# A change to a kernel

A Trainium2 kernel in raw Bass. Each change is traced through the code before it is run; then its result is given, and at the end why.

## The inputs

From the reference program:

~~~python
D_MODEL = 1024
BATCH = 1
SEQ = 512
DEPTH = 1
CHUNK = 64
LEFT_CHUNKS = 8
HEAD_DIM = 64
N_HEADS_A = 8
N_HEADS_B = 8
WIDTH_A = N_HEADS_A * HEAD_DIM
WIDTH_B = N_HEADS_B * HEAD_DIM
MAX_REL = 128
N_REL = 2 * MAX_REL + 1
QUERY_BLOCK = 128
D_FF = 2816
CONV_WIDTH = 3
IN_WIDTH = 3 * WIDTH_A + 3 * WIDTH_B + 2 * D_MODEL
EPS = 1e-6
PLE_DIM = 256
HG_HEADS = 4
HG_DK = 128
HG_DV = 128
HG_KW = HG_HEADS * HG_DK
HG_VW = HG_HEADS * HG_DV
HG_CHUNK = 64
FOX_HEADS = 8
FOX_DH = 64
FOX_W = FOX_HEADS * FOX_DH
FOX_BLOCK = 128
D_FF_2 = ((-(-8 * D_MODEL // 3) + 255) // 256) * 256
OFF_HG_Q = 0
OFF_HG_F = OFF_HG_Q + HG_KW
OFF_HG_I = OFF_HG_F + HG_KW
OFF_HG_G = OFF_HG_I + HG_VW
OFF_FOX_Q = OFF_HG_G + HG_VW
OFF_FOX_K = OFF_FOX_Q + FOX_W
OFF_FOX_V = OFF_FOX_K + FOX_W
OFF_FOX_F = OFF_FOX_V + FOX_W
OFF_GATE = OFF_FOX_F + FOX_HEADS
IN_COLS = OFF_GATE + 2 * D_MODEL
_drawn_inputs = setup_inputs
def setup_inputs(seed=0):
    out = dict(first_inputs(seed))
    for name, value in second_inputs(seed + 1).items():
        if name != "x":
            out[name + "_2"] = value
    return out
def setup_inputs(seed=0):
    import zlib
    import numpy as np
    out = dict(_drawn_inputs(seed))
    spreads = {}
    factors = {'norm1_g': 5.031,
     'q_norm_g': 8.0,
     'k_norm_g': 8.0,
     'rel_bias': 4.553,
     'norm2_g': 3.615,
     'ffn_conv_b': 7.32,
     'norm_mix_g_2': 6.45,
     'hg_lb_logits_2': 8.0,
     'hg_onorm_g_2': 8.0,
     'fox_q_norm_g_2': 21.637,
     'fox_k_norm_g_2': 8.0,
     'norm_ffn_g_2': 18.077,
     'norm_ple_g_2': 64.0,
     'p_2': 2.67,
     'w_ple_gate_2': 3.974,
     'w_ple_proj_2': 2.673}
    for name, (base, spread) in spreads.items():
        noise = np.random.default_rng([zlib.crc32(name.encode()), seed]).standard_normal(out[name].shape)
        drawn = base * np.exp(spread * noise) if base else spread * noise
        out[name] = __import__('jax').numpy.asarray(drawn.astype(out[name].dtype))
    for name, factor in factors.items():
        out[name] = (out[name] * factor).astype(out[name].dtype)
    return out
~~~

## The kernel

This version passes the check below. Parts that the changes do not touch are left out, as marked.

~~~python
import concourse.bass as bass
from concourse import mybir
from contextlib import ExitStack
F32 = mybir.dt.float32
F32R = mybir.dt.float32r
U32 = mybir.dt.uint32
ALU = mybir.AluOpType
ACT = mybir.ActivationFunctionType
AX = mybir.AxisListType
P = 128
S = 512
TB = S // P
D = 1024
DC = D // P
FF = 2816
FC = FF // P
NH = 8
HD = 64
HH = 4
CH = 64
NREL = 257
EPS = 1e-6
NEG = -1e30
SPLIT_SLOTS = 8
# ... lines 25 to 30 stand in the diff
PHASES = [Phase(*a) for a in (
# ... lines 32 to 38 stand in the diff
_slot = _group = 0
# ... lines 40 to 43 left out
    PH[_p.name] = _p
# ... lines 45 to 58 left out
def previous_group(name, g):
    if g:
        return name, g - 1
    i = PHASES.index(PH[name])
# ... lines 63 to 144 stand in the diff
        use[key] = (bank, count[bank])
        count[bank] += 1
    for x in SCHEDULE:
        if x[0] == "start":
            for j in range(4, 8):
# ... lines 150 to 178 stand in the diff
            for h in range(HH):
                take(("kt", h), 4 + h)
# ... lines 181 to 197 left out
USE = bank_uses()
def two_block_kernel(nc, a, out):
    ctx = ExitStack()
    with ctx:
# ... lines 202 to 204 left out
        at = [base]
        def place(name, shape, dt=F32, offset=None):
            n = 4
            for d in shape[1:]:
                n *= d
            if offset is None:
                offset = at[0]
                at[0] += n + (-n % 64)
            return nc.alloc_sbuf_tensor_at(name, shape, dt, offset=offset)
        xT = place("xT", [P, DC, S])
        h_hi = place("h_hi", [P, DC, S], F32R)
        h_lo = place("h_lo", [P, DC, S], F32R)
# ... lines 217 to 221 left out
        mean_h = place("mean_h", [P, P])
# ... lines 223 to 237 left out
        ctok = place("ctok", [P, TB, NH])
        decay = place("decay", [P, HH, NH])
        hstat = place("hstat", [P, TB, 3, HH])
# ... lines 241 to 246 stand in the diff
            return place(name, shape, dt, offset=U + kb * KB)
        work = [u(f"work{i}", 96 + 2 * i, [P, S]) for i in range(8)]
        sq_ring = [work[6], work[7]]
# ... lines 250 to 253 left out
        qk1 = {"qB": u("qB", 0, [P, 4, S]), "kB": u("kB", 8, [P, 4, S]), "qA": u("qA", 24, [P, 4, S]),
               "kA": u("kA", 32, [P, 4, S]), "fq": u("fq", 72, [P, 4, S]), "fk": u("fk", 80, [P, 4, S])}
# ... lines 256 to 259 left out
        yB = (u("yB_hi", 64, [P, 4, S], F32R), u("yB_lo", 72, [P, 4, S], F32R))
# ... lines 261 to 269 stand in the diff
        hq = u("hq", 0, [P, HH, S])
        hk = u("hk", 8, [P, HH, S])
        hb = u("hb", 16, [P, HH, S])
# ... lines 273 to 275 left out
        hE = u("hE", 48, [P, HH, S])
        hQ = u("hQ", 56, [P, HH, S])
        hK = u("hK", 64, [P, HH, S])
        state = u("state", 0, [P, NH, S])
# ... lines 280 to 286 stand in the diff
        pT_lo = u("pT_lo", 8, [P, 2, S], F32R)
        otok = u("otok", 32, [P, TB, D])
        ps = [ctx.enter_context(nc.psum_tensor(f"bank{i}", [P, S], F32)) for i in range(8)]
# ... lines 290 to 294 left out
        slot_used = sem("slot_used")
        tile_done = sem("tile_done")
        taken = {"a": sem("taken_act"), "d": sem("taken_dve")}
        act_seq, dve_seq, pool_seq = sem("act_seq"), sem("dve_seq"), sem("pool_seq")
        bank_free = {b: sem(f"bank_free{b}") for b in range(4, 8)}
# ... lines 300 to 307 left out
        sq_ready, sq_used = sem("sq_ready"), sem("sq_used")
        rstd_ready = sem("rstd_ready")
        hf_ready, hhi_ready, hlo_ready = sem("hf_ready"), sem("hhi_ready"), sem("hlo_ready")
        qkrs_ready = sem("qkrs_ready")
        qk_ready = {n: sem(f"{n}_ready") for n in ("qA", "kA", "fq", "fk")}
        A = {}
        for kind in "BAF":
# ... lines 315 to 317 left out
        mix_ready, mixhi_ready, mixlo_ready = sem("mix_ready"), sem("mixhi_ready"), sem("mixlo_ready")
        up_sem = {n: {k: sem(f"{n}_{k}") for k in (
            "first", "conv1", "conv2", "silu", "prod", "hi", "lo")} for n in ("up1", "up2")}
        hgs = {n: sem(f"hg_{n}") for n in (
            "lb", "lb_exp", "fg", "k", "log", "b", "diff", "exp", "Q", "K", "lev_done", "merged", "zero",
            "eb", "el", "kt_done", "kt", "u_done", "state", "o_done", "o_sq", "o_ms", "o_rs",
            "o_tok", "ot_done", "y", "yhi", "ylo", "scale", "kd")}
        ff = {n: sem(f"fox_{n}") for n in (
            "w_hi", "w_lo", "mm", "x", "e", "l", "logf", "cmm", "c", "ct", "ctsb", "row_mm", "rows")}
# ... lines 327 to 332 stand in the diff
            p = PH[name]
            if k == p.kc - 1:
# ... lines 335 to 340 left out
        def tile_taken(e, name, g, n):
            who = OWNER[name][n]
            e.wait_ge(taken[who], taken_before(name, g, who) + (OWNER[name][:n + 1].count(who)))
        def bank_wait(e, key):
            b, n = USE[key]
            if n:
                e.wait_ge(bank_free[b], n)
            return ps[b]
# ... lines 349 to 429 left out
        def _(e):
            seq = [0]
            def link(ins):
                seq[0] += 1
                ins.then_inc(pool_seq, 1)
                e.wait_ge(pool_seq, seq[0])
# ... lines 436 to 455 left out
            for x in SCHEDULE:
# ... lines 457 to 481 left out
                elif x[0] == "att" and x[1] == "B" and 0 <= x[2] - 1 < STEPS:
# ... lines 483 to 486 left out
                    e.tensor_tensor(w[:, 0:n], w[:, 0:n], after[i % 2][:, 0:n], ALU.mult).then_inc(A["B"]["p_ready"], 1)
                elif x[0] == "hg_decay":
# ... lines 489 to 495 stand in the diff
                    e.wait_ge(hgs["exp"], x[1] + 1)
                    if x[1]:
                        e.wait_ge(hgs["lev_done"], HH * x[1])
                    e.tensor_tensor(o_, k_, e_, ALU.mult).then_inc(hgs["K"], 1)
        def att_act(e, kind, i):
            a_, ring = A[kind], work[i % 4]
            n = (i // NH + 1) * P
            if i < STEPS and kind == "B":
# ... lines 504 to 507 left out
                e.activation(ring[:, 0:n], ring[:, 0:n], ACT.Sigmoid).then_inc(a_["beta_ready"], 1)
            elif i < STEPS:
                k = 0 if kind == "A" else 1
# ... lines 511 to 520 stand in the diff
                b, use = USE[("ot", kind, qb)]
# ... lines 522 to 574 left out
        def _(e):
            seq = [0]
            def link(ins):
                seq[0] += 1
                ins.then_inc(act_seq, 1)
                e.wait_ge(act_seq, seq[0])
            def hi(pos, s, name=None, g=None, k=None):
                r = pos % RAW_SLOTS
                e.wait_ge(raw_full[r], (s - pos) * (32 // RAW_SLOTS) + 32 * (pos // RAW_SLOTS + 1))
# ... lines 584 to 591 stand in the diff
                    e.wait_ge(sq_used, n - 1)
                e.activation(sq_ring[n % 2][:, :], src, ACT.Square).then_inc(sq_ready, 1)
            for x in SCHEDULE:
# ... lines 595 to 598 left out
                elif what == "slot":
                    _, name, g, k = x
                    s = PH[name].slot0 + g * PH[name].kc + k + SPLIT_SLOTS
                    if s < SLOTS:
                        hi(s, s, name, g, k)
# ... lines 604 to 611 stand in the diff
                        e.wait_ge(hf_ready, x[1] * DC + j + 1)
                        e.activation(h_hi[:, j, :], work[j % 2][:, :], ACT.Copy).then_inc(hhi_ready, 1)
                elif what == "take":
                    _, name, g = x
                    for n in range(4):
# ... lines 617 to 621 left out
                        elif name in ("qB", "kB", "qA", "kA", "fq", "fk"):
                            e.activation(qk1[name][:, n, :], ps[n][:, :], ACT.Copy,
                                         scale=HD ** -0.5 if name == "qB" else 1.0).then_inc(taken["a"], 1)
# ... lines 625 to 676 stand in the diff
                    e.wait_ge(hgs["kd"], 1)
                    e.activation(hK[:, :, :], hK[:, :, :], ACT.Exp).then_inc(hgs["el"], 1)
                elif what == "hg_kt":
                    for h in range(HH):
                        e.wait_ge(hgs["kt_done"], h + 1)
                        b, use = USE[("kt", h)]
# ... lines 683 to 688 stand in the diff
                        if pr:
                            e.wait_ge(hgs["o_ms"], pr)
                        e.activation(work[0][:, :], ps[b][:, :], ACT.Square).then_inc(hgs["o_sq"], 1)
# ... lines 692 to 706 left out
        def take_dve(e, name, g, link):
            for n in range(4):
# ... lines 709 to 712 left out
                if name in ("qB", "kB", "qA", "kA", "fq", "fk"):
                    e.tensor_scalar(qk1[name][:, n, :], ps[n][:, :], HD ** -0.5 if name == "qB" else 1.0, None,
                                    ALU.mult).then_inc(taken["d"], 1)
# ... lines 716 to 738 stand in the diff
                    e.tensor_tensor(xT[:, j, :], xT[:, j, :], t, ALU.add).then_inc(x_ready, 1)
            if name in ("branchA", "branchF"):
# ... lines 741 to 752 stand in the diff
                    e.wait_ge(a_["tr_done"], i - 3)
                b, use = USE[("sc", kind, i)]
# ... lines 755 to 769 left out
                else:
                    link(e.scalar_tensor_tensor(out=ring[:, 0:n], in0=ps[b][:, 0:n], scalar=ctok[:, qb, h:h + 1],
                                                in1=c_rows[:, h, 0:n], op0=ALU.add, op1=ALU.add))
# ... lines 773 to 793 stand in the diff
                if q:
                    e.wait_ge(a_["ot_done"], q)
# ... lines 796 to 800 left out
                else:
# ... lines 802 to 804 left out
# ... lines 805 to 811 stand in the diff
                b, use = USE[("ot", kind, q)]
# ... lines 813 to 851 left out
        def hg_dve(e, x, link):
            blocks = lambda t, w: t[:, :, :].rearrange("p h (n w) -> p (h n) w", w=w)
            if x[0] == "hg_decay":
# ... lines 855 to 859 left out
                tile_taken(e, "hf", 0, 3)
# ... lines 861 to 864 left out
                e.nop().then_inc(hgs["fg"], 1)
                e.wait_ge(hgs["log"], 1)
                for h in range(HH):
# ... lines 868 to 892 stand in the diff
                    o = hS[:, h, :].rearrange("p (n w) -> p n w", w=P)
                    mask = level_mask[:, lev:lev + 1, :].bitcast(U32).to_broadcast([P, TB, P])
# ... lines 895 to 938 left out
                    tile_taken(e, "hg", 0, 3)
# ... lines 940 to 948 left out
        def _(e):
            seq = [0]
            def link(ins):
                seq[0] += 1
                ins.then_inc(dve_seq, 1)
                e.wait_ge(dve_seq, seq[0])
            for x in SCHEDULE:
# ... lines 956 to 984 left out
                elif what == "norm":
# ... lines 986 to 993 left out
                    for j in range(DC):
                        if j + 1 < DC:
                            scaled(j + 1)
                        e.wait_ge(hhi_ready, x[1] * DC + j + 1)
                        e.tensor_tensor(h_lo[:, j, :], work[j % 2][:, :], h_hi[:, j, :].bitcast(F32), ALU.subtract).then_inc(hlo_ready, 1)
# ... lines 999 to 1034 stand in the diff
                    h = x[1]
# ... lines 1036 to 1038 left out
                elif what == "bias":
                    b, use = USE[x]
                    e.wait_ge(bias_mm, x[1] + 1)
# ... lines 1042 to 1048 stand in the diff
                        b, use = USE[("pT", c)]
# ... lines 1050 to 1061 left out
        def att_pe(e, kind, i):
            a_ = A[kind]
            qn, kn, vn, _ = kinds(kind)
            if i < STEPS:
                qb, h = divmod(i, NH)
                if i == 0:
# ... lines 1068 to 1071 left out
                    else:
                        e.wait_ge(qk_ready[qn], 4)
                        e.wait_ge(qk_ready[kn], 4)
                r = slice(64 * (h % 2), 64 * (h % 2) + 64)
# ... lines 1076 to 1089 stand in the diff
                    bank_wait(e, ("out", kind, qb))
# ... lines 1091 to 1094 left out
                e.wait_ge(bank_free[b], use + 1)
                for c in range(qb + 1):
# ... lines 1097 to 1103 stand in the diff
                e.wait_ge(a_["ot_ready"], q + 1)
# ... lines 1105 to 1108 left out
        def _(e):
# ... lines 1110 to 1121 left out
            def activations_ready(name, g, k):
                first = isinstance(g, int) and g == 0
                if not first:
                    return
                if name in norm_of and name in ("qB", "up1", "hq", "up2", "pgate"):
                    e.wait_ge(hlo_ready, norm_of[name] * DC + k + 1)
                elif name in ("out1", "out2"):
                    e.wait_ge(mixlo_ready, (DC if name == "out2" else 0) + k + 1)
                elif name.startswith("down") and k % 2 == 0:
# ... lines 1131 to 1160 left out
            def sum_squares(bank, weights, start, stop):
# ... lines 1162 to 1169 stand in the diff
# ... lines 1170 to 1182 left out
# ... lines 1183 to 1189 stand in the diff
# ... lines 1190 to 1196 left out
                elif what == "up":
                    name = x[1]
                    p = PH[name]
                    def group(g, u_):
                        def check(n):
                            if isinstance(g, int) and g == 0:
                                tile_taken(e, *previous_group(name, 0), n)
                            elif isinstance(g, int) and g == 1:
                                b, use = USE[(name, 4 + n)]
                                e.wait_ge(bank_free[b], use)
                            else:
                                tile_taken(e, name, g - 2, n)
# ... lines 1209 to 1219 stand in the diff
                    e.wait_ge(bias_full, 16)
# ... lines 1221 to 1228 stand in the diff
                        for k in range(DC):
                            for i, (l, r) in enumerate(((h_hi, wf_lo), (h_lo, wf_hi), (h_hi, wf_hi))):
# ... lines 1231 to 1237 stand in the diff
                        for t in range(tb + 1):
# ... lines 1239 to 1245 stand in the diff
                elif what == "foxc":
                    h = x[1]
                    if h == 0:
# ... lines 1249 to 1255 stand in the diff
                        e.wait_ge(hgs["K"], lev + 1)
# ... lines 1257 to 1279 left out
                        tile_taken(e, "hi", 0, 2)
                        tile_taken(e, "hi", 0, 3)
# ... lines 1282 to 1340 left out
~~~

## The check

Each version is built for the chip and then run in the instruction-level simulator with its race detector on. The run must end, and the outputs must be finite and agree with the reference within bounds. A version can fail by a data race, a semaphore race, a deadlock, NaN or inf, wrong values, a read of memory that it has not written, or a refusal by the build. The simulator fills memory that was never written with NaN and refuses most reads of bytes that still belong to an earlier tile. The race detector takes semaphore waits and drains, with what follows from them, as order. Queue order serves between TensorE's matmuls and transposes, except in the row-tile case below; on another engine it does not order a compute instruction's write after an earlier compute instruction's read, whatever the distance. It also counts as data races, when nothing orders them, two engines on one PSUM bank and 32-partition quadrant, reads included; two matmuls from different row tiles of one tiling mode into one bank and quadrant; and two Pool instructions in which different Q7 cores both read or both write the same 16 partitions, the cores being counted from each operand's start partition. A wait on an engine's compute instruction covers its earlier compute instructions. Most reads of SBUF or PSUM bytes last written under another tensor's name are refused, padding included.

## Change 1, to the kernel above

~~~diff
--- before.py
+++ after.py
@@ -25,6 +25,7 @@
 RAW_SLOTS = 4
 LEVELS = (32, 16, 8, 4, 2, 1)
 STEPS = TB * NH
+LAG = 3
 class Phase:
     def __init__(self, name, kc, groups):
         self.name, self.kc, self.groups = name, kc, groups
@@ -32,7 +33,7 @@
     ("qB", 8, 1), ("kB", 8, 1), ("vB", 8, 1), ("qA", 8, 1), ("kA", 8, 1), ("vA", 8, 1),
     ("gateB", 8, 2), ("branchB", 4, 2), ("gateA", 8, 2), ("branchA", 4, 2), ("out1", 8, 2),
     ("up1", 8, 11), ("down1", 22, 2),
-    ("hq", 8, 1), ("hf", 8, 1), ("hi", 8, 1), ("hg", 8, 1), ("fq", 8, 1), ("fk", 8, 1), ("fv", 8, 1),
+    ("hf", 8, 1), ("hq", 8, 1), ("hi", 8, 1), ("hg", 8, 1), ("fq", 8, 1), ("fk", 8, 1), ("fv", 8, 1),
     ("gateH", 8, 2), ("branchH", 4, 2), ("gateF", 8, 2), ("branchF", 4, 2), ("out2", 8, 2),
     ("up2", 8, 11), ("down2", 22, 2), ("pgate", 8, 2), ("pproj", 2, 2))]
 PH = {}
@@ -63,82 +64,71 @@
     return (PHASES[i - 1].name, PHASES[i - 1].groups - 1) if i else None
 def make_schedule():
     s = []
-    def groups(name, extras=(), g0=0, g1=None):
-        p = PH[name]
-        extras = list(extras)
-        todo = [(g, k) for g in range(g0, p.groups if g1 is None else g1) for k in range(p.kc)]
-        n, done = len(todo), 0
-        for i, (g, k) in enumerate(todo):
-            s.append(("slot", name, g, k))
-            if k == p.kc - 1:
-                s.append(("take", name, g))
-            upto = (i + 1) * len(extras) // n
-            s.extend(extras[done:upto])
-            done = upto
-    def spread(names, extras):
-        n = sum(PH[x].kc * PH[x].groups for x in names)
-        at = done = 0
-        for x in names:
-            at += PH[x].kc * PH[x].groups
-            upto = at * len(extras) // n
-            groups(x, extras[done:upto])
-            done = upto
-    def attention(kind):
-        return [("att", kind, i) for i in range(STEPS + 5)]
+    def run(names, plan=()):
+        behind = {}
+        for at, step in plan:
+            behind.setdefault(at, []).append(step)
+        n = 0
+        for name in names:
+            name, _, only = name.partition(":")
+            p = PH[name]
+            for g in range(p.groups) if not only else [int(only)]:
+                for k in range(p.kc):
+                    s.append(("slot", name, g, k))
+                    if k == p.kc - 1:
+                        s.append(("take", name, g))
+                    s.extend(behind.pop(n, ()))
+                    n += 1
+        assert not behind, behind
+    def spread(steps, first, last):
+        n = len(steps)
+        return [(first + i * (last - first + 1) // n, x) for i, x in enumerate(steps)]
+    def attention(kind, first, last):
+        return spread([("att", kind, i) for i in range(STEPS + LAG + 3)], first, last)
+    def head_norms(q, k, first):
+        plan = []
+        for i, (name, n) in enumerate([(x, n) for x in (q, k) for n in range(4)]):
+            plan += [(first + i, ("square", name, n)), (first + i + 1, ("scale", name, n))]
+        return sorted(plan, key=lambda x: (x[0], x[1][0] == "scale"))
+    def residual(name, norm):
+        run([name + ":0"])
+        run([name + ":1"], [(PH[name].kc - 4 + j, ("sumsq", norm, j)) for j in range(4)])
+        s.extend(("sumsq", norm, j) for j in range(4, 8))
+        s.append(("norm", norm))
     s.append(("start",))
     s.extend(("sumsq", 0, j) for j in range(DC))
     s.append(("norm", 0))
-    groups("qB")
-    groups("kB", [("bias", h) for h in range(NH)])
-    groups("vB")
-    b_steps, a_steps = attention("B"), attention("A")
-    spread(["qA"], b_steps[:11])
-    groups("kA", b_steps[11:20] + [("qknorm", "qA", n) for n in range(4)])
-    groups("vA", b_steps[20:] + [("qknorm", "kA", n) for n in range(4)])
-    spread(["gateB", "branchB"], a_steps)
-    groups("gateA")
-    groups("branchA")
-    sums = lambda n, a, b: [("sumsq", n, j) for j in range(a, b)]
-    groups("out1", g1=1)
-    groups("out1", [None] * 4 + sums(1, 0, 4), g0=1)
-    s.extend(sums(1, 4, 8))
-    s.append(("norm", 1))
+    run(["qB", "kB", "vB"], [(8 + h, ("bias", h)) for h in range(NH)])
+    run(["qA", "kA", "vA", "gateB", "branchB", "gateA"],
+        attention("B", 0, 23) + head_norms("qA", "kA", 24) + attention("A", 34, 62))
+    run(["branchA"])
+    residual("out1", 1)
     s.append(("up", "up1"))
-    groups("down1", g1=1)
-    groups("down1", [None] * 4 + sums(2, 0, 4), g0=1)
-    s.extend(sums(2, 4, 8))
-    s.append(("norm", 2))
-    groups("hq")
-    groups("hf")
-    s.append(("hg_decay",))
-    groups("hi", [("foxf",)])
-    groups("hg", [("hg_level", x) for x in range(2)])
-    hg = [("hg_level", x) for x in range(2, 7)]
-    spread(["fq"], hg)
-    groups("fk", [("hg_scale",), ("hg_kt",)] + [("qknorm", "fq", n) for n in range(4)])
-    groups("fv", [("hg_state", c) for c in range(7)] + [("qknorm", "fk", n) for n in range(4)]
-           + [("foxc", h) for h in range(0)])
-    s.extend(("hg_out", p) for p in range(TB + 1))
-    s.extend(("foxc", h) for h in range(NH))
-    f_steps = attention("F")
-    spread(["gateH", "branchH"], f_steps)
-    groups("gateF")
-    groups("branchF")
-    groups("out2", g1=1)
-    groups("out2", [None] * 4 + sums(3, 0, 4), g0=1)
-    s.extend(sums(3, 4, 8))
-    s.append(("norm", 3))
+    residual("down1", 2)
+    levels = []
+    for x in range(7):
+        levels.append((2 + 3 * x, ("hg_mm", x)))
+        if x < 5:
+            levels.append((2 + 3 * x, ("hg_prep", x + 1)))
+        levels.append((2 + 3 * x, ("hg_merge", x)))
+        if x < 5:
+            levels.append((2 + 3 * x, ("hg_qk", x + 1)))
+    run(["hf", "hq"], [(7, ("hg_decay",)), (15, ("hg_prep", 0)), (15, ("hg_qk", 0))])
+    run(["hi", "hg", "fq", "fk", "fv", "gateH", "branchH", "gateF"],
+        levels + [(1, ("foxf", 0)), (3, ("foxf", 1)), (4, ("foxf", 2))]
+        + [(21, ("hg_scale",)), (24, ("hg_kt",))] + [(26 + c, ("hg_state", c)) for c in range(7)]
+        + [(33 + 2 * p, ("hg_out", p)) for p in range(TB + 1)]
+        + head_norms("fq", "fk", 34) + [(42 + h // 2, ("foxc", h)) for h in range(NH)]
+        + attention("F", 46, 79))
+    run(["branchF"])
+    residual("out2", 3)
     s.append(("up", "up2"))
-    groups("down2", g1=1)
-    groups("down2", [None] * 4 + sums(4, 0, 4), g0=1)
-    s.extend(sums(4, 4, 8))
-    s.append(("norm", 4))
-    groups("pgate", [("pT",)])
-    groups("pproj")
+    residual("down2", 4)
+    run(["pgate"], [(8, ("pT",))])
+    run(["pproj"])
     s.append(("finish",))
-    return [x for x in s if x is not None]
+    return s
 SCHEDULE = make_schedule()
-PAIRS = ("SC0", "SC1", "PT", "OUT")
 def bank_uses():
     use, count = {}, [0] * 8
     def take(key, bank):
@@ -150,29 +140,27 @@
                 take(("x", j), j)
         elif x[0] == "sumsq" and x[2] == 0:
             take(("norm", x[1]), 4)
-        elif x[0] == "qknorm":
+        elif x[0] == "scale":
             take(x, 4 + x[2] % 2)
         elif x[0] == "bias":
             take(x, 4 + x[1] % 2)
         elif x[0] == "foxf":
-            take(("foxf", 0), 5)
-            take(("foxf", 1), 5)
-            take(("foxf", 2), 5)
+            take(x, 5)
         elif x[0] == "foxc":
             take(x, 4 + x[1] % 2)
         elif x[0] == "att":
             kind, i = x[1:]
             if i < STEPS:
                 take(("sc", kind, i), 4 + i % 2)
-            if 0 <= i - 2 < STEPS:
-                take(("pt", kind, i - 2), 6)
-            j = i - 3
+            if 0 <= i - LAG < STEPS:
+                take(("pt", kind, i - LAG), 6)
+            j = i - LAG - 1
             if 0 <= j < STEPS and j % NH == 0:
                 take(("out", kind, j // NH), 7)
-            j = i - 5 + 1
+            j = i - LAG - 2
             if j > 0 and j % NH == 0:
                 take(("ot", kind, j // NH - 1), 6)
-        elif x[0] == "hg_level":
+        elif x[0] == "hg_mm":
             for h in range(HH):
                 take(("lev", x[1], h), 4 + h)
         elif x[0] == "hg_kt":
@@ -241,6 +229,7 @@
         wf_raw = place("wf_raw", [P, DC, NH])
         wf_hi = place("wf_hi", [P, DC, NH], F32R)
         wf_lo = place("wf_lo", [P, DC, NH], F32R)
+        cT = place("cT", [NH, S])
         U = at[0]
         assert U + 112 * KB <= nc.sbuf_usable_end, (U, nc.sbuf_usable_end)
         def u(name, kb, shape, dt=F32):
@@ -261,9 +250,8 @@
         yA = (u("yA_hi", 80, [P, 4, S], F32R), u("yA_lo", 88, [P, 4, S], F32R))
         keep = [u(f"keep{i}", 80 + 2 * i, [P, S]) for i in range(2)]
         after = [u(f"after{i}", 84 + 2 * i, [P, S]) for i in range(2)]
-        sig = {"gateB": u("sigB", 0, [P, DC, S]), "gateA": u("sigA", 24, [P, DC, S]),
-               "gateH": u("sigH", 56, [P, DC, S]), "gateF": u("sigF", 72, [P, DC, S]),
-               "pgate": u("sigP", 16, [P, DC, S])}
+        sig_halves = {"gateB": (0, 8), "gateA": (16, 24), "gateH": (56, 64), "gateF": (40, 72), "pgate": (16, 24)}
+        sig = {name: [u(f"{name}{i}", kb, [P, 4, S]) for i, kb in enumerate(v)] for name, v in sig_halves.items()}
         g_hi = u("g_hi", 0, [P, FC, S], F32R)
         g_lo = u("g_lo", 44, [P, FC, S], F32R)
         acc = u("acc", 88, [P, 4, S])
@@ -280,7 +268,6 @@
         hKt = u("hKt", 16, [P, HH, S])
         yH = (u("yH_hi", 48, [P, 4, S], F32R), u("yH_lo", 16, [P, 4, S], F32R))
         yF = (u("yF_hi", 0, [P, 4, S], F32R), u("yF_lo", 8, [P, 4, S], F32R))
-        cT = work[5]
         c_rows = u("c_rows", 24, [P, NH, S])
         ptok = u("ptok", 0, [P, TB, 256])
         pT_hi = u("pT_hi", 4, [P, 2, S], F32R)
@@ -327,6 +314,8 @@
         p_full, p_done, p_hi, p_lo = (sem(n) for n in ("p_full", "p_done", "p_hi", "p_lo"))
         fin_done, fin_copied, out_full = sem("fin_done"), sem("fin_copied"), sem("out_full")
         bias_mm, bias_ready = sem("bias_mm"), sem("bias_ready")
+        def gate(name, j):
+            return sig[name][j // 4][:, j % 4, :]
         def kinds(kind):
             return {"B": ("qB", "kB", "vB", yB), "A": ("qA", "kA", "vA", yA), "F": ("fq", "fk", "fv", yF)}[kind]
         def slots_used(e, name, g, k):
@@ -489,7 +478,7 @@
                     e.wait_ge(x_ready, 3 * DC)
                     link(e.memset(hQ[:, :, :], 0.0))
                     e.memset(hK[:, :, :], 0.0).then_inc(hgs["zero"], 1)
-                elif x[0] == "hg_level" and x[1] < 6:
+                elif x[0] == "hg_qk":
                     m = LEVELS[x[1]]
                     k_, e_, o_ = (t[:, :, :].rearrange("p h (n w) -> p (h n) w", w=2 * m)[:, :, 0:m] for t in (hk, hE, hK))
                     e.wait_ge(hgs["zero"], 1)
@@ -511,10 +500,10 @@
                 e.wait_ge(a_["s_ready"], i + 1)
                 e.activation(ring[:, 0:n], ring[:, 0:n], ACT.Exp, scale=-1.0 if kind == "A" else 1.0,
                              bias=mneg[:, k, i:i + 1], accum_out=rsum[:, k, i:i + 1]).then_inc(a_["p_ready"], 1)
-            j = i - 2
+            j = i - LAG
             if kind == "F" and 0 <= j < STEPS:
                 pt_out(e, kind, j, lambda o, s: e.activation(o, s, ACT.Copy))
-            j = i - 4
+            j = i - LAG - 2
             if j > 0 and j % NH == 0:
                 qb = j // NH - 1
                 e.wait_ge(a_["ot_done"], qb + 1)
@@ -584,8 +573,13 @@
                 if name:
                     slots_used(e, name, g, k)
                 e.activation(w_hi[:, pos % SPLIT_SLOTS, :], w_raw[:, r, :], ACT.Copy).then_inc(hi_full, 1)
-            sq_n = [0]
-            def square(src, ready=None):
+            table = [None]
+            def uses(name):
+                if name == "ln_exp" and table[0] != name:
+                    e.preload_act_table_set("natural_log_exp_and_others")
+                table[0] = name
+            sq_n, sum_n = [0], [0]
+            def square(src):
                 n = sq_n[0]
                 sq_n[0] += 1
                 if n >= 2:
@@ -604,8 +598,10 @@
                 elif what == "sumsq":
                     e.wait_ge(x_ready, x[1] * DC + x[2] + 1)
                     square(xT[:, x[2], :])
+                    sum_n[0] += 1
                 elif what == "norm":
-                    e.wait_ge(sq_used, sq_n[0])
+                    uses("ln_exp")
+                    e.wait_ge(sq_used, sum_n[0])
                     link(e.activation(work[3][:, :], ps[4][:, :], ACT.Ln, bias=EPS))
                     e.activation(work[2][:, :], work[3][:, :], ACT.Exp, scale=-0.5).then_inc(rstd_ready, 1)
                     for j in range(DC):
@@ -625,52 +621,63 @@
                         elif name in vtok:
                             e.activation(vtok[name][:, n, :], ps[n][:, :], ACT.Copy).then_inc(taken["a"], 1)
                         elif name in sig:
-                            e.activation(sig[name][:, 4 * g + n, :], ps[n][:, :], ACT.Sigmoid).then_inc(taken["a"], 1)
+                            uses("sigmoid")
+                            e.activation(gate(name, 4 * g + n), ps[n][:, :], ACT.Sigmoid).then_inc(taken["a"], 1)
                         elif name in ("hq", "hg"):
                             dst = hq if name == "hq" else hgate
+                            uses("silu")
                             e.activation(dst[:, n, :], ps[n][:, :], ACT.Silu).then_inc(taken["a"], 1)
                         elif name == "hf":
+                            uses("sigmoid")
                             e.activation(hk[:, n, :], ps[n][:, :], ACT.Sigmoid).then_inc(taken["a"], 1)
                     if name in ("branchA", "branchF"):
                         for n in range(4):
                             j = 4 * g + n
                             e.wait_ge(mix_ready, (DC if name == "branchF" else 0) + j + 1)
-                            e.activation(h_hi[:, j, :], sig["gateA" if name == "branchA" else "gateF"][:, j, :],
-                                         ACT.Copy).then_inc(mixhi_ready, 1)
-                elif what == "qknorm":
+                            e.activation(h_hi[:, j, :], gate("gateA" if name == "branchA" else "gateF", j), ACT.Copy).then_inc(mixhi_ready, 1)
+                elif what == "square":
+                    tile_taken(e, x[1], 0, x[2])
+                    square(qk1[x[1]][:, x[2], :])
+                elif what == "scale":
                     _, name, n = x
-                    tile_taken(e, name, 0, n)
-                    n_sq = sq_n[0]
-                    sq_n[0] += 1
+                    uses("ln_exp")
+                    b, use = USE[x]
                     count = {"qA": 0, "kA": 4, "fq": 8, "fk": 12}[name] + n
-                    if count:
-                        prev = [(m, c) for m in ("qA", "kA", "fq", "fk") for c in range(4)][count - 1]
+                    t = work[4 + n % 2]
+                    if count >= 2:
+                        prev = [(m, c) for m in ("qA", "kA", "fq", "fk") for c in range(4)][count - 2]
                         e.wait_ge(qk_ready[prev[0]], prev[1] + 1)
-                    e.activation(work[7][:, :], qk1[name][:, n, :], ACT.Square).then_inc(sq_ready, 1)
-                    e.wait_ge(sq_used, n_sq + 1)
-                    b, use = USE[x]
-                    link(e.activation(work[7][:, :], ps[b][:, :], ACT.Ln, bias=EPS))
+                    sum_n[0] += 1
+                    e.wait_ge(sq_used, sum_n[0])
+                    link(e.activation(t[:, :], ps[b][:, :], ACT.Ln, bias=EPS))
                     e.nop().then_inc(bank_free[b], 1)
-                    e.activation(work[7][:, :], work[7][:, :], ACT.Exp, scale=-0.5).then_inc(qkrs_ready, 1)
+                    e.activation(t[:, :], t[:, :], ACT.Exp, scale=-0.5).then_inc(qkrs_ready, 1)
                 elif what == "att":
+                    uses("sigmoid" if x[1] == "B" else "ln_exp")
                     att_act(e, x[1], x[2])
                 elif what == "up":
+                    uses("silu")
                     up_act(e, x[1], hi)
-                elif what == "foxf":
+                elif x == ("foxf", 0):
                     e.wait_ge(small_full, 32)
                     e.activation(wf_hi[:, :, :], wf_raw[:, :, :], ACT.Copy).then_inc(ff["w_hi"], 1)
+                elif x == ("foxf", 1):
+                    uses("ln_exp")
                     e.wait_ge(ff["x"], 1)
                     link(e.activation(fx[:, 1, :, :], fx[:, 1, :, :], ACT.Exp))
                     e.activation(fx[:, 1, :, :], fx[:, 1, :, :], ACT.Ln, bias=1.0).then_inc(ff["l"], 1)
                 elif what == "hg_decay":
+                    uses("ln_exp")
                     e.wait_ge(hgs["lb"], 1)
                     e.activation(lb[:, 1:3, :], lb[:, 1:3, :], ACT.Exp).then_inc(hgs["lb_exp"], 1)
                     e.wait_ge(hgs["fg"], 1)
                     e.activation(hE[:, :, :], hE[:, :, :], ACT.Ln).then_inc(hgs["log"], 1)
-                elif what == "hg_level" and x[1] < 6:
+                elif what == "hg_prep":
+                    uses("ln_exp")
                     e.wait_ge(hgs["diff"], x[1] + 1)
                     e.activation(hE[:, :, :], hE[:, :, :], ACT.Exp).then_inc(hgs["exp"], 1)
                 elif what == "hg_scale":
+                    uses("ln_exp")
                     e.wait_ge(hgs["K"], 6)
                     e.wait_ge(hgs["Q"], 6)
                     e.activation(hE[:, :, :], hb[:, :, :], ACT.Exp).then_inc(hgs["eb"], 1)
@@ -683,6 +690,7 @@
                         e.activation(hKt[:, h, :], ps[b][:, :], ACT.Copy).then_inc(bank_free[b], 1)
                 elif what == "hg_out":
                     if x[1] < TB:
+                        uses("ln_exp")
                         pr = x[1]
                         b, use = USE[("ho", pr)]
                         e.wait_ge(hgs["o_done"], pr + 1)
@@ -716,23 +724,23 @@
                 elif name in vtok:
                     e.tensor_copy(vtok[name][:, n, :], ps[n][:, :]).then_inc(taken["d"], 1)
                 elif name in ("branchB", "branchH"):
-                    t = sig["gate" + name[-1]][:, j, :]
+                    t = gate("gate" + name[-1], j)
                     tile_taken(e, "gate" + name[-1], g, n)
                     e.tensor_tensor(t, ps[n][:, :], t, ALU.mult).then_inc(taken["d"], 1)
                 elif name in ("branchA", "branchF"):
                     first, second = ("gateB", "gateA") if name == "branchA" else ("gateH", "gateF")
-                    t = sig[second][:, j, :]
+                    t = gate(second, j)
                     tile_taken(e, second, g, n)
                     e.tensor_tensor(t, ps[n][:, :], t, ALU.mult).then_inc(taken["d"], 1)
                     e.wait_ge(taken["d"], taken_before(name, g, "d") + n + 1)
-                    e.tensor_tensor(t, t, sig[first][:, j, :], ALU.add).then_inc(mix_ready, 1)
+                    e.tensor_tensor(t, t, gate(first, j), ALU.add).then_inc(mix_ready, 1)
                 elif name in ("out1", "out2", "down1", "down2"):
                     k = {"out1": 1, "down1": 2, "out2": 3, "down2": 4}[name]
                     e.tensor_tensor(xT[:, j, :], ps[n][:, :], xT[:, j, :], ALU.add).then_inc(x_ready, 1)
                     e.wait_ge(x_ready, k * DC + j + 1)
                     e.nop().then_inc(taken["d"], 1)
                 elif name == "pproj":
-                    t = sig["pgate"][:, j, :]
+                    t = gate("pgate", j)
                     tile_taken(e, "pgate", g, n)
                     e.tensor_tensor(t, ps[n][:, :], t, ALU.mult).then_inc(taken["d"], 1)
                     e.wait_ge(taken["d"], taken_before(name, g, "d") + n + 1)
@@ -741,12 +749,23 @@
                 for n in range(4):
                     j = 4 * g + n
                     e.wait_ge(mixhi_ready, (DC if name == "branchF" else 0) + j + 1)
-                    e.tensor_tensor(h_lo[:, j, :], sig["gateA" if name == "branchA" else "gateF"][:, j, :],
+                    e.tensor_tensor(h_lo[:, j, :], gate("gateA" if name == "branchA" else "gateF", j),
                                     h_hi[:, j, :].bitcast(F32), ALU.subtract).then_inc(mixlo_ready, 1)
         def att_dve(e, kind, i, link):
             a_, ring = A[kind], work[i % 4]
             qb, h = divmod(i, NH)
             n = (qb + 1) * P
+            j = i - 1
+            if kind == "B" and 0 <= j < STEPS:
+                m = (j // NH + 1) * P
+                e.wait_ge(a_["keep_ready"], j + 1)
+                if j >= 2:
+                    e.wait_ge(a_["p_ready"], j - 1)
+                k_, o_ = keep[j % 2], after[j % 2]
+                link(e.memset(o_[:, m - 1:m], 1.0))
+                rev = lambda t, lo_, hi_: t[:, hi_ - 1:(lo_ - 1 if lo_ else None):-1]
+                e.tensor_tensor_scan(rev(o_, 0, m - 1), rev(k_, 1, m), rev(k_, 1, m), 1.0,
+                                     ALU.mult, ALU.bypass).then_inc(a_["after_ready"], 1)
             if i < STEPS:
                 e.wait_ge(a_["sc_done"], i + 1)
                 if i >= 4:
@@ -773,21 +792,10 @@
                     e.nop().then_inc(bank_free[b], 1)
                     link(e.tensor_tensor(ring[:, n - P:n], ring[:, n - P:n], causal[:, :], ALU.add))
                     e.tensor_reduce(mneg[:, 1, i:i + 1], ring[:, 0:n], axis=AX.X, op=ALU.max, negate=True).then_inc(a_["s_ready"], 1)
-            j = i - 1
-            if kind == "B" and 0 <= j < STEPS:
-                m = (j // NH + 1) * P
-                e.wait_ge(a_["keep_ready"], j + 1)
-                if j >= 2:
-                    e.wait_ge(a_["p_ready"], j - 1)
-                k_, o_ = keep[j % 2], after[j % 2]
-                link(e.memset(o_[:, m - 1:m], 1.0))
-                rev = lambda t, lo_, hi_: t[:, hi_ - 1:(lo_ - 1 if lo_ else None):-1]
-                e.tensor_tensor_scan(rev(o_, 0, m - 1), rev(k_, 1, m), rev(k_, 1, m), 1.0,
-                                     ALU.mult, ALU.bypass).then_inc(a_["after_ready"], 1)
-            j = i - 2
+            j = i - LAG
             if kind != "F" and 0 <= j < STEPS:
                 pt_out(e, kind, j, lambda o, s: e.tensor_copy(o, s))
-            j = i - 3
+            j = i - LAG - 1
             if 0 <= j < STEPS and j % NH == NH - 1:
                 q = j // NH
                 e.wait_ge(a_["pv_done"], j + 1)
@@ -805,7 +813,7 @@
                     link(e.tensor_tensor(o3, p3, rinv[:, k, c][:, :, None].to_broadcast([P, NH, HD]), ALU.mult))
                 e.nop().then_inc(bank_free[b], 1)
                 e.nop().then_inc(a_["ot_ready"], 1)
-            j = i - 4
+            j = i - LAG - 2
             if j > 0 and j % NH == 0:
                 q = j // NH - 1
                 e.wait_ge(a_["yhi"], q + 1)
@@ -868,25 +876,28 @@
                     ins = e.tensor_tensor_scan(hb[:, h, :], chunk_start[:, :], hE[:, h, :], 0.0, ALU.mult, ALU.add)
                 link(ins)
                 link(e.memset(hS[:, :, :], 0.0))
-            elif x[0] == "hg_level":
+            elif x[0] == "hg_prep":
+                lev, m = x[1], LEVELS[x[1]]
+                b_, e_ = blocks(hb, 2 * m), blocks(hE, 2 * m)
+                mid = b_[:, :, m - 1:m].to_broadcast([P, HH * S // (2 * m), m])
+                if lev:
+                    e.wait_ge(hgs["K"], lev)
+                    e.wait_ge(hgs["Q"], lev)
+                e.tensor_tensor(e_[:, :, 0:m], mid, b_[:, :, 0:m], ALU.subtract)
+                link(e.tensor_tensor(e_[:, :, m:], b_[:, :, m:], mid, ALU.subtract))
+                e.nop().then_inc(hgs["diff"], 1)
+            elif x[0] == "hg_qk":
+                lev, m = x[1], LEVELS[x[1]]
+                q_, e_, Q_ = (blocks(t, 2 * m) for t in (hq, hE, hQ))
+                e.wait_ge(hgs["exp"], lev + 1)
+                if lev:
+                    e.wait_ge(hgs["lev_done"], HH * lev)
+                else:
+                    e.wait_ge(hgs["zero"], 1)
+                    tile_taken(e, "hq", 0, 3)
+                e.tensor_tensor(Q_[:, :, m:], q_[:, :, m:], e_[:, :, m:], ALU.mult).then_inc(hgs["Q"], 1)
+            elif x[0] == "hg_merge":
                 lev = x[1]
-                if lev < 6:
-                    m = LEVELS[lev]
-                    b_, e_, q_, Q_ = (blocks(t, 2 * m) for t in (hb, hE, hq, hQ))
-                    mid = b_[:, :, m - 1:m].to_broadcast([P, HH * S // (2 * m), m])
-                    if lev:
-                        e.wait_ge(hgs["K"], lev)
-                        e.wait_ge(hgs["Q"], lev)
-                    e.tensor_tensor(e_[:, :, 0:m], mid, b_[:, :, 0:m], ALU.subtract)
-                    link(e.tensor_tensor(e_[:, :, m:], b_[:, :, m:], mid, ALU.subtract))
-                    e.nop().then_inc(hgs["diff"], 1)
-                    e.wait_ge(hgs["exp"], lev + 1)
-                    if lev:
-                        e.wait_ge(hgs["lev_done"], HH * lev)
-                    else:
-                        e.wait_ge(hgs["zero"], 1)
-                        tile_taken(e, "hq", 0, 3)
-                    e.tensor_tensor(Q_[:, :, m:], q_[:, :, m:], e_[:, :, m:], ALU.mult).then_inc(hgs["Q"], 1)
                 for h in range(HH):
                     b, use = USE[("lev", lev, h)]
                     e.wait_ge(hgs["lev_done"], HH * lev + h + 1)
@@ -999,36 +1010,39 @@
                     e.nop().then_inc(bank_free[4], 1)
                 elif what == "take":
                     take_dve(e, x[1], x[2], link)
-                elif what == "qknorm":
+                elif what == "scale":
                     _, name, n = x
                     count = {"qA": 0, "kA": 4, "fq": 8, "fk": 12}[name] + n
                     e.wait_ge(qkrs_ready, count + 1)
                     t = qk1[name][:, n, :]
                     g = {"qA": qk_gain[:, 0:1], "kA": vec[:, 41:42], "fq": qk_gain[:, 1:2], "fk": vec[:, 43:44]}[name]
-                    e.scalar_tensor_tensor(out=t, in0=t, scalar=g, in1=work[7][:, :], op0=ALU.mult, op1=ALU.mult).then_inc(qk_ready[name], 1)
+                    e.scalar_tensor_tensor(out=t, in0=t, scalar=g, in1=work[4 + n % 2][:, :], op0=ALU.mult, op1=ALU.mult).then_inc(qk_ready[name], 1)
                 elif what == "att":
                     att_dve(e, x[1], x[2], link)
                 elif what == "up":
                     up_dve(e, x[1])
-                elif what == "foxf":
+                elif x == ("foxf", 0):
                     e.wait_ge(ff["w_hi"], 1)
                     e.tensor_tensor(wf_lo[:, :, :], wf_raw[:, :, :], wf_hi[:, :, :].bitcast(F32), ALU.subtract).then_inc(ff["w_lo"], 1)
                     e.wait_ge(ff["mm"], 1)
-                    b, use = USE[("foxf", 0)]
+                    b, use = USE[x]
                     link(e.tensor_tensor(fx[:, 0, :, :], ps[b][:, 0:32].rearrange("p (t h) -> p t h", h=NH),
                                          fbias[:, None, :].to_broadcast([P, TB, NH]), ALU.add))
                     e.nop().then_inc(bank_free[b], 1)
                     e.scalar_tensor_tensor(out=fx[:, 1, :, :], in0=fx[:, 0, :, :], scalar=-1.0, in1=fx[:, 0, :, :],
                                            op0=ALU.mult, op1=ALU.min).then_inc(ff["x"], 1)
+                elif x == ("foxf", 1):
                     e.wait_ge(ff["l"], 1)
                     e.scalar_tensor_tensor(out=fx[:, 2, :, :], in0=fx[:, 0, :, :], scalar=0.0, in1=fx[:, 1, :, :],
                                            op0=ALU.min, op1=ALU.subtract).then_inc(ff["logf"], 1)
                     e.wait_ge(ff["cmm"], 1)
-                    b, use = USE[("foxf", 1)]
-                    e.tensor_copy(ctok[:, :, :], ps[b][:, 0:32].rearrange("p (t h) -> p t h", h=NH)).then_inc(bank_free[b], 1)
+                    b, use = USE[x]
+                    link(e.tensor_copy(ctok[:, :, :], ps[b][:, 0:32].rearrange("p (t h) -> p t h", h=NH)))
+                    e.nop().then_inc(bank_free[b], 1)
+                elif x == ("foxf", 2):
                     e.wait_ge(ff["ct"], 1)
-                    b, use = USE[("foxf", 2)]
-                    link(e.tensor_scalar(cT[0:NH, :], ps[b][0:NH, :], -1.0, None, ALU.mult))
+                    b, use = USE[x]
+                    link(e.tensor_scalar(cT[:, :], ps[b][0:NH, :], -1.0, None, ALU.mult))
                     e.nop().then_inc(bank_free[b], 1)
                     e.nop().then_inc(ff["ctsb"], 1)
                 elif what == "foxc":
@@ -1042,7 +1056,7 @@
                     link(e.tensor_copy(bias_mask[:, x[1], :], ps[b][:, :]))
                     e.nop().then_inc(bank_free[b], 1)
                     e.nop().then_inc(bias_ready, 1)
-                elif what in ("hg_decay", "hg_level", "hg_scale", "hg_state", "hg_out"):
+                elif what in ("hg_decay", "hg_prep", "hg_qk", "hg_merge", "hg_scale", "hg_state", "hg_out"):
                     hg_dve(e, x, link)
                 elif what == "pT":
                     for c in range(2):
@@ -1076,14 +1090,14 @@
                 n = (qb + 1) * P
                 bank = bank_wait(e, ("sc", kind, i))
                 e.matmul(bank[:, 0:n], qk1[qn][r, h // 2, qb * P:n], qk1[kn][r, h // 2, 0:n], start=True, stop=True).then_inc(a_["sc_done"], 1)
-            j = i - 2
+            j = i - LAG
             if 0 <= j < STEPS:
                 bank = bank_wait(e, ("pt", kind, j))
                 e.wait_ge(a_["p_ready"], j + 1)
                 for c in range(j // NH + 1):
                     mm = e.transpose(bank[:, c * P:(c + 1) * P], work[j % 4][:, c * P:(c + 1) * P], ident[:, :])
                 mm.then_inc(a_["tr_done"], 1)
-            j = i - 3
+            j = i - LAG - 1
             if 0 <= j < STEPS:
                 qb, h = divmod(j, NH)
                 if h == 0:
@@ -1097,7 +1111,7 @@
                     mm = e.matmul(ps[7][:, h * HD:(h + 1) * HD], work[4 + j % 2][:, c * P:(c + 1) * P],
                                   vtok[vn][:, c, h * HD:(h + 1) * HD], start=c == 0, stop=c == qb)
                 mm.then_inc(a_["pv_done"], 1)
-            j = i - 4
+            j = i - LAG - 2
             if j > 0 and j % NH == 0:
                 q = j // NH - 1
                 bank = bank_wait(e, ("ot", kind, q))
@@ -1162,8 +1176,7 @@
                 n = sq_n[0]
                 sq_n[0] += 1
                 e.wait_ge(sq_ready, n + 1)
-                e.matmul(bank[:, :], weights[:, :], sq_src[0], start=start, stop=stop).then_inc(sq_used, 1)
-            sq_src = [None]
+                e.matmul(bank[:, :], weights[:, :], sq_ring[n % 2][:, :], start=start, stop=stop).then_inc(sq_used, 1)
             for x in SCHEDULE:
                 what = x[0]
                 if what == "start":
@@ -1183,7 +1196,6 @@
                 elif what == "sumsq":
                     if x[2] == 0:
                         bank_wait(e, ("norm", x[1]))
-                    sq_src[0] = sq_ring[sq_n[0] % 2][:, :]
                     sum_squares(ps[4], mean_d, x[2] == 0, x[2] == DC - 1)
                 elif what == "slot":
                     _, name, g, k = x
@@ -1209,11 +1221,8 @@
                         for k in range(p.kc):
                             slot(name, g, k, 4 * u_, check)
                     up_groups(e, p, group)
-                elif what == "qknorm":
-                    _, name, n = x
-                    bank = bank_wait(e, x)
-                    sq_src[0] = work[7][:, :]
-                    sum_squares(bank, mean_h, True, True)
+                elif what == "scale":
+                    sum_squares(bank_wait(e, x), mean_h, True, True)
                 elif what == "att":
                     att_pe(e, x[1], x[2])
                 elif what == "bias":
@@ -1221,8 +1230,8 @@
                     e.wait_ge(const_ready, 1)
                     bank = bank_wait(e, x)
                     e.matmul(bank[:, :], reverse[:, :], bias_up[:, x[1], :], start=True, stop=True).then_inc(bias_mm, 1)
-                elif what == "foxf":
-                    bank = bank_wait(e, ("foxf", 0))
+                elif x == ("foxf", 0):
+                    bank = bank_wait(e, x)
                     e.wait_ge(ff["w_lo"], 1)
                     for tb in range(TB):
                         c = slice(tb * P, (tb + 1) * P)
@@ -1231,7 +1240,8 @@
                                 mm = e.matmul(bank[:, tb * NH:(tb + 1) * NH], l[:, k, c], r[:, k, :],
                                               start=k == 0 and i == 0, stop=k == DC - 1 and i == 2)
                     mm.then_inc(ff["mm"], 1)
-                    bank = bank_wait(e, ("foxf", 1))
+                elif x == ("foxf", 1):
+                    bank = bank_wait(e, x)
                     e.wait_ge(ff["logf"], 1)
                     e.wait_ge(const_ready, 2)
                     for tb in range(TB):
@@ -1239,7 +1249,8 @@
                             mm = e.matmul(bank[:, tb * NH:(tb + 1) * NH], (tri if t == tb else ones)[:, :],
                                           fx[:, 2, t, :], start=t == 0, stop=t == tb)
                     mm.then_inc(ff["cmm"], 1)
-                    bank = bank_wait(e, ("foxf", 2))
+                elif x == ("foxf", 2):
+                    bank = bank_wait(e, x)
                     for tb in range(TB):
                         mm = e.transpose(bank[0:NH, tb * P:(tb + 1) * P], ctok[:, tb, :], ident[:, :])
                     mm.then_inc(ff["ct"], 1)
@@ -1249,7 +1260,7 @@
                         e.wait_ge(ff["ctsb"], 1)
                     bank = bank_wait(e, x)
                     e.matmul(bank[:, :], ident[0:NH, h:h + 1].to_broadcast([NH, P]), cT[0:NH, :], start=True, stop=True).then_inc(ff["row_mm"], 1)
-                elif what == "hg_level":
+                elif what == "hg_mm":
                     lev = x[1]
                     if lev < 6:
                         e.wait_ge(hgs["Q"], lev + 1)
~~~

### Trace

1. The hunks in order.
   - `LAG = 3` is added. `PHASES` puts `hf` (8,1) before `hq`.
   - `make_schedule` is rewritten: `run` with positions, `head_norms` split into `square`/`scale`, `hg_level` split into `hg_mm`/`hg_prep`/`hg_qk`/`hg_merge`, and `foxf` split in three.
   - `bank_uses` takes its keys from the new steps; `pt` moves from lag 2 to `LAG`.
   - `cT` [8,512] gets its own 2 KiB instead of `work[5]`. `sig` becomes halves: gateB 0/8, gateA 16/24, gateH 56/64, gateF 40/72, pgate 16/24.
   - ACT: `uses`, `sum_n`, `square` into `sq_ring`, `scale` into `work[4 + n % 2]`.
   - DVE: the B scan moves ahead of the score work; hg and foxf are split.
   - PE: `sum_squares` always reads `sq_ring[n % 2]`; transposes and value matmuls are one step later.

2. Head norms. `head_norms("qA","kA",24)` gives square i at 24+i and scale i at 25+i, the square sorted first. Could PE and ACT disagree on the ring? ACT square n waits `sq_used >= n-1`, i.e. matmul n-2, which PE emits in scale n-2, earlier in the list. Scale i waits `sq_used >= sum_n`, its own matmul. First trip: square 0, square 1, scale 0. Last: square 7, scale 6, scale 7. PE's `sq_n` and ACT's `sum_n` both advance once per sumsq or scale, so the counts agree.

3. `work[4]`/`work[5]` are now rstd buffers and also attention's transposed probabilities. Attention B is emitted by position 23, and its PE reads precede the head-norm matmul that ACT waits for through `sq_used`. For reuse, count 2 waits for `qk_ready` of count 0. Attention A writes these buffers only after `tr_done`, and PE waited for `qk_ready` 4 of q and k first. Closed by those waits.

4. Attention lag. Ring `work[i % 4]`: at step i, PE transposes j = i-3, and step i+1 rewrites that slot. DVE's `if i >= 4` guard, printed in part, waits `a_["tr_done"], i - 3`: at i = 4 it needs one transpose (j = 0), which PE emits at step 3. No cycle. For B, DVE step i runs scan i-1 before scores i; scan i-1 needs `keep_ready` i, produced in ACT step i-1. Pool then multiplies for i-1 and PE transposes i-3. That closes.

5. Gate halves. In the first long run, qA is 0-7, kA 8-15, vA 16-23, gateB 24-39, branchB 40-47, gateA 48-63. Attention A has 38 steps in 34..62; the last is at 34 + 37*29//38 = 62. The gateA g1 take at 63 writes KiB 24-32, qA's place, after its last use. In the second run the gateF g1 take at 79 writes KiB 72-80 (`fq`). Only step 37 also stands at 79, after the take, and it does nothing but the output transpose and the writes of `yF` from it; the last score step is 31. Closed. What lies at KiB 16-24 and 40-48 is partly left out.

6. hg levels. At position 2+3x: mm x, prep x+1, merge x, qk x+1. Prep x+1 waits K and Q >= x+1, both made at qk x. Qk x+1 waits `lev_done >= 4(x+1)`, from mm x. For x = 0, K and Q come from position 15 of the hf/hq run. For x = 5 and 6 nothing is prepared. Bank 5: foxf 0 at 1, lev 0 at 2, foxf 1 at 3, foxf 2 at 4, lev 1 at 5, taken and freed in this order. `ctok` is linked before the bank is released, which is what PE's transposes now depend on. Closed.

7. Space: 2 KiB more ahead of `U`. The total cannot be formed, since several `place` lines are left out.

8. Now the phase swap itself. Who makes PE wait for the newly normalized activations? The helper reads: `if name in norm_of and name in ("qB", "up1", "hq", "up2", "pgate"):` then `e.wait_ge(hlo_ready, norm_of[name] * DC + k + 1)`. These five are the first phases after norms 0 to 4 in the old order. The diff leaves this line alone. The first phase after norm 2 is now `hf`, for which the test is false; its other printed branches are `out1`/`out2` and `down...`, false as well. The wait `hlo_ready >= 17+k` now comes only in `hq`, eight slots later.

9. Does something else order `hf` behind norm 2?
   - Weight splits: ACT runs `hi` for position s + 8, so hf k=0 is split at down1 g1 k=14 and hf k=7 at k=21, all before `("norm", 2)`. Their signals say nothing about `h_hi`.
   - PSUM tiles: the previous group is down1 g1, released on `taken` after the residual add. That comes before ACT's squares j=4..7 and the norm.
   - PE's own norm work: the last `sum_squares` waits `sq_ready`, which precedes Ln, Exp and the writes to `h_hi`.
   - `foxf` 0 comes at position 1 of the next run, after hf.

   None covers it.

10. First trip of hf: PE reads `h_hi[:, 0, :]` and `h_lo[:, 0, :]`. Meanwhile ACT, after `sq_used` 24, runs Ln and Exp, DVE scales, ACT writes `h_hi[:, 0, :]` (`hhi_ready` 17), and DVE writes `h_lo[:, 0, :]` (`hlo_ready` 17). No semaphore joins write and read. k = 3 and k = 7 are the same. The Trainium skill's overview says each engine has its own stream and synchronizes only through semaphores. PE would normally arrive first and multiply norm 1's values still in these buffers, so the values would be wrong too.

11. Weighing. The missing wait at `hf` is certain on every schedule: the race detector sees unordered ACT/DVE writes and PE reads of `h_hi` and `h_lo` while the program runs, before outputs are compared. Wrong values would follow but are met later. The space total and the partly hidden buffer places are only possibilities. The forecast is a data race at the first hf matmuls.

Verdict before the run: it fails with a data race (chance of passing: 4 in 100).

### Result

The version failed with a data race.

~~~text
RaceCondition: Single-core race (core 0)
WRITE(h_hi_50) without proper synchronization with prior op READ(h_hi_50) which is PE instruction #3431, but this WRITE is only synchronized with PE instructions through #3419.
Prior Instruction I-11351 :  PE Matmult out=[dt.float32@bank3_set:[[512, 128], [1, 512]]] in=[dt.float32r@h_hi_50_set:[[4096, 128], [1, 512]], dt.float32r@w_hi_53_set+2432:[[4096, 128], [1, 128]]] start_tensor_calc=False stop_tensor_calc=False tile_size=(128, 128) tile_position=(0, 0)  update:S[slot_used]++1
Current Instruction I-3746 : ACT Activation wait:S[hf_ready]>=17 out=[dt.float32r@h_hi_50_set:[[4096, 128], [1, 512]]] in=[dt.float32@work0_80_set:[[512, 128], [1, 512]], 0, 1, 0] func=ActivationFunctionType.Copy  update:S[hhi_ready]++1
~~~

## Trying a fix

Steps 8 to 10 found it: the message's Matmult reads `h_hi` and updates `slot_used`, and the ACT Copy with `hf_ready>=17` is norm 2's write of `h_hi[:, 0, :]`. The tuple in `activations_ready` must name `hf`, now the first reader after that norm, instead of `hq`.

~~~diff
--- before.py
+++ after.py
@@ -1138,5 +1138,5 @@
                 if not first:
                     return
-                if name in norm_of and name in ("qB", "up1", "hq", "up2", "pgate"):
+                if name in norm_of and name in ("qB", "up1", "hf", "up2", "pgate"):
                     e.wait_ge(hlo_ready, norm_of[name] * DC + k + 1)
                 elif name in ("out1", "out2"):
~~~

At `hf`, group 0, PE now waits `hlo_ready >= 17 + k`, up to 24, which follows both the `h_hi` and `h_lo` writes. The later `hq` reads are covered by the same waits in PE's stream. The left-out `norm_of` likely maps `hf` to 2; if it lacks the name, the race stays. A second fault in the new attention order or in the buffer places could still show, but the printed waits give none. Chance of passing: 82 in 100.

The patched version passed the check.

The run confirms the repair in the simulator; the patched version was not run on a chip. The patch cures the fault: it moves the wait to the phase that needs it and adds no order beyond that need. It gives up only an overlap of `hf` with norm 2 that was never valid. That `norm_of` maps `hf` to 2 was a guess at a left-out line, marked as likely; the run supports it.

## Why change 1 failed

The Trainium skill's overview gives the rule: engines run in parallel and synchronize only through semaphores. A reader on PE needs a wait on the signal that follows the last write by ACT and DVE. Before the change, `hq` was the first phase after norm 2, so its place in the name list protected every later reader on the same PE queue.

A chip would be harmed: nothing in the code holds PE back, so `hf` can multiply norm 1's leftover values or a mixture.

The trace in hindsight. The forecast was right, by the real cause. Steps 8 and 9 decided it: the untouched name list, then each other possible order excluded. Step 10 has one false number: "after `sq_used` 24". `sum_n` also counts the eight `scale` steps of qA and kA, so norm 2 waits for 8+8+8+8 = 32; 24 is norm 1's value. The finding does not depend on it.

Step 8 takes norm 2 for `hq` from `norm_of`, whose definition is left out; `hf_ready>=17` and the passing run support it. Step 7 left the space total open; the version built, and that settles it. Step 5's partly hidden buffer places, and the closings of steps 2 to 6, are supported in the simulator by the patched version, which keeps those lines.

To carry over. When phases are reordered, look for literal lists of phase names that carry a wait, and check that the phase that now reads each producer's data first is named there or is ordered after the producer by another wait.
